# A change to a kernel

A Trainium2 kernel in raw Bass. Each change is traced through the code before it is run; then its result is given, and at the end why.

## The inputs

From the reference program:

~~~python
D_MODEL = 1024
BATCH = 1
SEQ = 256
DEPTH = 2
GRID_W = 64
CTX_LEN = 256
N_MIXERS = 2
N_RET_LAYERS = (DEPTH + 1) // 2
N_DIFF_LAYERS = DEPTH // 2
RET_HEADS = 4
RET_DK = D_MODEL // RET_HEADS
RET_DV = 2 * RET_DK
RET_CHUNK = 128
RET_IN = 2 * RET_HEADS * RET_DK + 3 * RET_HEADS * RET_DV
DIFF_HEADS = 8
DIFF_D = D_MODEL // (2 * DIFF_HEADS)
DIFF_Q_BLOCK = 128
FFN_HIDDEN = ((8 * D_MODEL // 3 + 127) // 128) * 128
CONV_W = 3
ROPE_BASE = 10000.0
EPS = 1e-6
DEPTH_2 = 1
HEAD_DIM = 64
N_HEADS_A = 8
N_HEADS_B = 8
D_A = N_HEADS_A * HEAD_DIM
D_B = N_HEADS_B * HEAD_DIM
N_IDX_HEADS = 8
IDX_DIM = 64
D_RNN = 512
N_RNN_BLOCKS = 8
RNN_BLOCK = D_RNN // N_RNN_BLOCKS
CONV_WIDTH = 4
LRU_C = 8.0
D_FF = 4 * D_MODEL
MOBA_BLOCK = 256
MOBA_TOPK = 3
DSA_MAX_TOPK = 256
Q_BLOCK = 128
N_BUCKETS = 32
MAX_DISTANCE = 128
N_BRANCHES = 3
N_ATTN_HEADS = N_HEADS_A + N_HEADS_B
NEG = -1e30
D_IN = sum(IN_SPLITS)
IN_OFFSETS = tuple(int(o) for o in np.cumsum(IN_SPLITS)[:-1])
def setup_inputs(seed=0):
    out = dict(first_inputs(seed))
    for name, value in second_inputs(seed + 1).items():
        if name != "x":
            out[name + "_2"] = value
    return out
def setup_inputs(seed=0):
    import zlib
    import numpy as np
    out = dict(_drawn_inputs(seed))
    spreads = {}
    factors = {'diff_lq1': 2.963,
     'diff_lk1': 4.29,
     'diff_lq2': 2.922,
     'diff_lk2': 3.953,
     'ffn_conv_b': 5.168,
     'b_r_2': 8.0,
     'b_i_2': 4.522}
    for name, (base, spread) in spreads.items():
        noise = np.random.default_rng([zlib.crc32(name.encode()), seed]).standard_normal(out[name].shape)
        drawn = base * np.exp(spread * noise) if base else spread * noise
        out[name] = __import__('jax').numpy.asarray(drawn.astype(out[name].dtype))
    for name, factor in factors.items():
        out[name] = (out[name] * factor).astype(out[name].dtype)
    return out
~~~

## The kernel

This version passes the check below. Parts that the changes do not touch are left out, as marked.

~~~python
import math
from contextlib import ExitStack
import numpy as np
import concourse.bass as bass
from concourse import mybir
ALU = mybir.AluOpType
ACT = mybir.ActivationFunctionType
AX = mybir.AxisListType
F32 = mybir.dt.float32
F32R = mybir.dt.float32r
BF16 = mybir.dt.bfloat16
P = 128
D = 1024
KD = D // P
SEQ, CTX = 256, 256
TOK = SEQ + CTX
# ... lines 17 to 20 left out
FT = FH // P
# ... lines 22 to 28 left out
UNIT = 1024
SLOTS = 4
# ... lines 31 to 40 left out
    half = width // 2
# ... lines 42 to 96 left out
    for k, q0, w, _ in blocks:
# ... lines 98 to 105 left out
class Track:
# ... lines 107 to 111 left out
    def mark(self, ins, sem):
        ins.then_inc(sem, 1)
        self.n[sem.name] = self.n.get(sem.name, 0) + 1
        self.last = sem
    def settle(self):
        if self.last is not None:
            self.eng.wait_ge(self.last, self.value(self.last))
    def enter(self, i, per):
        self.i, self.per, self.start = i, {s.name: c for s, c in per.items()}, dict(self.n)
    def leave(self, rounds):
        for name in set(self.n) | set(self.per):
            grown = self.n.get(name, 0) - self.start.get(name, 0)
            assert grown == self.per.get(name, 0), (name, grown, self.per.get(name, 0))
            self.n[name] = self.n.get(name, 0) + (rounds - 1) * grown
        self.i, self.per = None, {}
class Count:
# ... lines 128 to 131 left out
    def next(self):
        v = self.now()
        self.base += 1
        return v
    def enter(self, i, per):
        self.i, self.per, self.start = i, per, self.base
    def leave(self, rounds):
        assert self.base - self.start == self.per, (self.base, self.start, self.per)
        self.base += (rounds - 1) * self.per
        self.i = None
def ds(i, n):
    return slice(i, i + n) if isinstance(i, int) else bass.ds(i, n)
def build(nc, a, out):
    ctx = ExitStack()
    with ctx:
# ... lines 147 to 155 left out
        uh = sb("uh", [P, KD, TOK], F32R)
# ... lines 157 to 161 left out
        res = sb("res", [P, 4, D])
        junk = sb("junk", [P, D], BF16)
        ident = sb("ident", [P, P])
# ... lines 165 to 172 left out
        acol = sb("acol", [P, 2, 8])
        st = sb("st", [P, 80])
# ... lines 175 to 177 left out
        epsc = sb("epsc", [P, 1])
# ... lines 179 to 184 left out
        ps = ctx.enter_context(nc.psum_tensor("ps", [P, 8, 512], F32))
# ... lines 186 to 212 left out
        xn = area(8, 4, D)
# ... lines 214 to 219 left out
        first = [area(kb, UNIT) for kb in (0, 4, 40, 44, 54, 58, 71, 75)]
# ... lines 221 to 268 left out
        def mcols(k, c0, n):
            return mcol[:, layer[0], k, c0:c0 + n]
# ... lines 271 to 275 left out
        def pair_of(u, q):
            return u[:, 2 * q:2 * q + 2, 0:SEQ]
        def low_pair_of(u, q):
            return u[:, 2 * q:2 * q + 2, SEQ:TOK]
# ... lines 280 to 285 stand in the diff
            return 0 if (h, t) == ((1, 1) if i == LAST else (1, 0)) else 2
        def score_base(i, h, t, heads_q, heads_v):
            return heads_q if (i, h, t) == (LAST, 0, 0) else heads_v + score_bank(i, h, t)
        LAST = DH // 2 - 1
# ... lines 290 to 308 left out
        hi_done = sem("hi_done")
        lo_done = sem("lo_done")
        ak_hi, ak_lo = sem("ak_hi"), sem("ak_lo")
        unit_used = sem("unit_used")
        turned = sem("turned")
        act_evac = sem("act_evac")
        emptied = sem("emptied")
        act_own = sem("act_own")
        vec_own = sem("vec_own")
# ... lines 318 to 339 left out
        h_ready = sem("h_ready")
        rms_done = sem("rms_done")
# ... lines 342 to 344 left out
        u_half = sem("u_half")
        half_done, y_squared = sem("half_done"), sem("y_squared")
        u_high = sem("u_high")
        u_low = sem("u_low")
# ... lines 349 to 352 left out
        ffn_lin = sem("ffn_lin")
# ... lines 354 to 388 left out
        S_DIF = S_UP0 + 11 + 6
        S_UP1 = S_DIF + 8 + 2
# ... lines 391 to 393 left out
        def _(sp):
# ... lines 395 to 400 left out
            def load_unit(parts, j):
                pieces = parts(j)
                for dst, src in pieces:
                    sp.dma_start(dst, src).then_inc(raw_loaded[j], 32 // len(pieces))
# ... lines 405 to 420 left out
            sp.dma_start(res[:, 0:2, :], a["x"][0].rearrange("(t p) n -> p t n", p=P)).then_inc(rows_in[0], 16)
            sp.dma_start(res[:, 2:4, :], a["ctx"][0].rearrange("(t p) n -> p t n", p=P)).then_inc(rows_in[1], 16)
# ... lines 423 to 506 left out
        def _(pe):
            S, G, A = Count(), Count(), Count()
            def open_group():
                half = 4 * (G.base % 2)
                g = G.next()
                if not (isinstance(g, int) and g < 2):
                    pe.wait_ge(emptied, g - 1)
                return half
# ... lines 515 to 518 left out
            def units(fresh=False):
                s = S.next()
                for j in range(SLOTS):
                    pe.wait_ge(lo_done, s * SLOTS + (j + 1))
                    if fresh:
                        pe.wait_ge(u_low, SLOTS * (turned_norms[0] - 1) + (j + 1))
                    yield j
            def step_tokens(tiles, n=512, skip=lambda t: 0, fresh=False):
                hb = open_group()
                for j in units(fresh):
                    for k in range(2):
                        for t in tiles:
                            c = skip(t)
                            rh, rl = (w[:, j, k * n + c:(k + 1) * n] for w in (wh, wl))
                            f = 2 * j + k
                            mm = three(ps[:, hb + t, c:n], uh[:, f, t * P:(t + 1) * P], ul[:, f, t * P:(t + 1) * P],
                                       rh, rl, f == 0, f == KD - 1)
# ... lines 536 to 543 stand in the diff
                            if f:
                                pe.matmul(ps[:, hb + m, 0:SEQ], ll, uh[:, f, 0:SEQ], start=False, stop=False)
                            mm = pe.matmul(ps[:, hb + m, :], lh, uh[:, f, :], start=f == 0, stop=f == KD - 1)
                            if f == 0:
                                mm = pe.matmul(ps[:, hb + m, 0:SEQ], ll, uh[:, f, 0:SEQ], start=False, stop=False)
                    mm.then_inc(unit_used, 1)
            def ada_matmuls(n, u, src, bank):
# ... lines 551 to 562 left out
            def step_down(bank0, tiles, first, last, late=True, kt=None, half=False, src=None, finish=False, apart=False):
# ... lines 564 to 567 left out
                for p, some in enumerate(passes):
# ... lines 569 to 571 left out
                    for j in range(SLOTS):
# ... lines 573 to 585 left out
                        if p == len(passes) - 1:
                            mm.then_inc(unit_used, 1)
                        elif j == SLOTS - 1:
                            mm.then_inc(rows_done, 1)
            def finish_apart(bank0, tiles):
                for c in range(2):
                    for j in range(SLOTS):
# ... lines 593 to 595 left out
                        if c:
                            mm.then_inc(unit_used, 1)
                        elif j == SLOTS - 1:
                            mm.then_inc(half_done, 1)
            def turn_rows(batch, n, loads):
                pe.wait_ge(rows_loaded[batch], 16 * loads)
                begin_row()
                pe.transpose(ps[:, side, 0:n], rows[0:n, batch, :], ident[0:n, 0:n]).then_inc(turned, 1)
            row_groups = Count()
            def begin_row():
                G.next()
# ... lines 607 to 633 stand in the diff
            def all_emptied():
                pe.wait_ge(emptied, G.now())
            pe.wait_ge(ident_loaded, 16)
            def turn_part(tile0, xns, hb, tiles=range(2)):
                for t in tiles:
                    pe.wait_ge(xn_ready, tile0 + t + 1)
                    for f in range(KD):
                        mm = pe.transpose(normed_out(hb, f)[:, t * P:(t + 1) * P], xns[t][:, f * P:(f + 1) * P], ident[:, :])
# ... lines 642 to 656 left out
            def turn_table():
# ... lines 658 to 660 left out
                pe.matmul(ps[0:16, side, 0:384], tab, hot, start=True, stop=True).then_inc(turned, 1)
# ... lines 662 to 665 left out
            def dense_first(half):
                G.next()
                S.next()
                for j in range(SLOTS):
                    pe.wait_ge(lo_done, j + 1)
                    for z in range(2):
                        pe.wait_ge(part_low, 2 * j + z + 1 if j == 0 else 2 * j + 2)
                        for i in range(4):
# ... lines 674 to 680 left out
                            if z and i == 3:
                                mm.then_inc(unit_used, 1)
# ... lines 683 to 708 left out
            def dense_tokens(half):
                G.next()
                base = S.next() * SLOTS
                for j in range(SLOTS):
# ... lines 713 to 718 left out
                    mm.then_inc(unit_used, 1)
                    yield j
            def dense_qk(half):
                G.next()
                base = S.next() * SLOTS
                for j in range(SLOTS):
# ... lines 725 to 728 left out
                    mm.then_inc(unit_used, 1)
# ... lines 730 to 742 left out
            def turn_gate(q, half):
                pe.wait_ge(ada_taken, 5 + q)
                pe.transpose(ps[0:16, half + 3, 256:256 + P], gate_cols, ident[:, :]).then_inc(gate_turned, 1)
# ... lines 746 to 847 left out
            def project_rows(half, part):
                for s in range(RH):
                    x = A.next()
                    base = S.next() * SLOTS
                    for j in range(SLOTS):
# ... lines 853 to 860 left out
                        mm.then_inc(unit_used, 1)
# ... lines 862 to 885 left out
            def dense_features(half, passes=((0, TOK),), fresh=0):
# ... lines 887 to 890 left out
                for x, (c, n) in enumerate(passes):
                    for j in range(SLOTS):
                        pe.wait_ge(lo_done, base + j + 1)
                        if fresh:
                            pe.wait_ge(part_low, SLOTS * (fresh + x - 1) + j + 1)
# ... lines 896 to 901 left out
                        if x == len(passes) - 1:
                            mm.then_inc(unit_used, 1)
# ... lines 904 to 929 left out
            def project(nt, steps, late=True, src=None, half=False, kt=0, apart=False):
                halves = [open_group() for _ in range(nt // 2)]
# ... lines 932 to 946 left out
            def project_parts(x_half, c_half):
                bank0 = lambda t: (x_half, c_half)[t // 2] + 2 * (t % 2)
                x, base = A.next(), S.next() * SLOTS
                for tiles in ((0, 1), (2, 3)):
                    open_group()
                    for j in range(SLOTS):
# ... lines 953 to 958 left out
                        if tiles[0]:
                            mm.then_inc(unit_used, 1)
# ... lines 961 to 968 left out
                for tiles in ((0,), (1,), (2, 3)):
                    for j in range(SLOTS):
# ... lines 971 to 976 left out
                        if tiles[0] == 2:
                            mm.then_inc(unit_used, 1)
# ... lines 979 to 1044 left out
            def project_qk(i):
# ... lines 1046 to 1056 left out
                for x, tiles in enumerate(passes):
                    for j in range(SLOTS):
# ... lines 1059 to 1069 left out
                        if x == len(passes) - 1:
                            mm.then_inc(unit_used, 1)
                        yield SLOTS * x + j
            def project_v(i):
# ... lines 1074 to 1078 left out
                for j in units():
# ... lines 1080 to 1086 left out
                    mm.then_inc(unit_used, 1)
# ... lines 1088 to 1101 left out
            def heads_apart(units):
                for c in range(2):
                    for j in units:
# ... lines 1105 to 1107 left out
                        if c:
                            mm.then_inc(unit_used, 1)
                        elif j == units[-1]:
                            mm.then_inc(half_done, 1)
            def project_heads():
# ... lines 1113 to 1115 left out
                for s in range(2):
                    base = S.next() * SLOTS
                    for half in (range(0, 2), range(2, 4)):
                        apart = s == 1 and half[0] == 2
                        for z in ((0,), (1,)) if apart else ((0, 1),):
# ... lines 1121 to 1123 left out
                            for j in half:
# ... lines 1125 to 1133 left out
                                if 1 in z:
                                    mm.then_inc(unit_used, 1)
# ... lines 1136 to 1156 left out
            for k in project_heads():
# ... lines 1158 to 1165 left out
                    turn_dprob(LAST, 1, heads_v)
                    values(LAST, range(0, 1))
                elif k == 4:
                    values(LAST, range(1, 2))
# ... lines 1170 to 1176 stand in the diff
                step_features(fresh=True)
                step_features()
            S.leave(5)
            G.leave(5)
            step_features()
            project(2, 6, half=True, apart=True)
            turned_norms[0] += 1
            tiles_half = open_group()
            def turn_tile(t):
                n = 3 * turned_norms[0] - 2
                for f in range(KD):
                    if f % 4 == 0:
                        pe.wait_ge(xn_vec, n + 2 * t + f // 4)
                    mm = pe.transpose(ps[:, tiles_half + 2 * t + f // 4, (f % 4) * P:(f % 4 + 1) * P], xn[:, t, f * P:(f + 1) * P], ident[:, :])
                    if f % 4 == 3:
                        mm.then_inc(turned, 1)
            def mix_first():
# ... lines 1194 to 1200 stand in the diff
                            pe.wait_ge(lo_done, s * SLOTS + (j + 1))
                        if j in (0, 2):
                            pe.wait_ge(u_low, low + 2 * t + j // 2 + 1)
                        unit_h, unit_l = first_unit(j) if j < 3 else (wh[:, j, :], wl[:, j, :])
                        for k in range(2):
                            f = 2 * j + k
                            mm = three(ps[:, half + t, :], uh[:, f, t * P:(t + 1) * P], ul[:, f, t * P:(t + 1) * P],
                                       unit_h[:, k * 512:(k + 1) * 512], unit_l[:, k * 512:(k + 1) * 512], f == 0, f == KD - 1)
                        if t:
                            mm.then_inc(unit_used, 1)
# ... lines 1211 to 1216 left out
            def mix_step(kind, fresh=False):
# ... lines 1218 to 1220 left out
                for j in units(fresh):
# ... lines 1222 to 1235 left out
                    mm.then_inc(unit_used, 1)
                    yield j, 4 - half
            def other_emptied():
                pe.wait_ge(emptied, G.now() - 1)
# ... lines 1240 to 1373 left out
            def rows_by_tile(half, lh8, ll8, kt, first, last, done, apart=False):
                base = S.next() * SLOTS
                for t in range(2):
# ... lines 1377 to 1379 left out
                    for j in range(SLOTS):
# ... lines 1381 to 1385 left out
                        if t:
                            mm.then_inc(unit_used, 1)
# ... lines 1388 to 1390 left out
            def tile_apart(half, lh8, ll8, kt):
                for c in range(2):
                    for j in range(SLOTS):
                        mm = three(ps[:, half + 2 + c, :], lh8[:, kt + j, P:2 * P], ll8[:, kt + j, P:2 * P],
                                   wh[:, j, c * 512:(c + 1) * 512], wl[:, j, c * 512:(c + 1) * 512], False, j == SLOTS - 1)
                        if c:
                            mm.then_inc(unit_used, 1)
                        elif j == SLOTS - 1:
                            mm.then_inc(half_done, 1)
                        if (c, j) == (1, 0):
                            raw_half[0] = open_group()
                            turn_raw(0, range(KD))
# ... lines 1403 to 1405 left out
            def turn_raw(t, features):
                pe.wait_ge(h_ready, 7 + (t + features[0] // 4 if t else 0))
                for f in features:
                    mm = pe.transpose(raw_turned(raw_half[0], f)[:, t * P:(t + 1) * P], res[:, t, f * P:(f + 1) * P], ident[:, :])
# ... lines 1410 to 1416 stand in the diff
                    unit_h, unit_l = first_unit(j) if j < 3 else (wh[:, j, :], wl[:, j, :])
                    for k in range(2):
# ... lines 1419 to 1424 stand in the diff
                            mm = pe.matmul(ps[:, hb + m, :], unit_h[:, o], uh[:, f, :], start=f == 0, stop=f == KD - 1)
                            if f == 0:
                                mm = pe.matmul(ps[:, hb + m, 0:SEQ], unit_l[:, o], uh[:, f, 0:SEQ], start=False, stop=False)
                    mm.then_inc(unit_used, 1)
                    if j == 0:
                        pe.wait_ge(u_low, low + 4)
                        turn_raw(1, range(4, KD))
# ... lines 1432 to 1449 left out
            G.next()
            G.next()
            pe.wait_ge(mg_lo, 1)
            for t, j in rows_by_tile(half, ctx_h, ctx_l, 0, True, False, wo_rows):
                if (t, j) == (0, 1):
                    turn_merged(1, 4 - half)
                elif (t, j) == (0, 3):
# ... lines 1457 to 1463 stand in the diff
                G.enter(i, 2)
                step_features()
                step_features()
            S.leave(3)
            G.leave(3)
            project(2, 8, apart=True)
        @block.scalar
        def _(act):
            T = Track(act)
            W, S, Q = Count(), Count(), Count()
            par = Count()
            A = Count()
            norms = [0]
            def split(size=UNIT, late=None, n=0, units=range(SLOTS)):
                s = W.next() if units[-1] == SLOTS - 1 else W.now()
                if late:
                    A.next()
                for j in units:
                    act.wait_ge(raw_loaded[j], s * 32 + 32)
                    if not (isinstance(s, int) and s == 0):
                        act.wait_ge(unit_used, s * SLOTS + (j - SLOTS + 1))
                    T.mark(act.activation(wh[:, j, 0:size], raw[:, j, 0:size], ACT.Copy), hi_done)
                    if late:
                        T.mark(act.activation(ah[:, j, 0:n], late(j), ACT.Copy), ak_hi)
            def step_full():
# ... lines 1489 to 1491 left out
                act.wait_ge(unit_used, S.next() * SLOTS + SLOTS)
                return half
            def group_full():
                half = 4 * (par.base % 2)
                par.next()
                T.settle()
                act.wait_ge(turned, Q.next() + 1)
                return half
# ... lines 1500 to 1523 left out
            def split_rows(part, s, units):
                W.next() if units[-1] == SLOTS - 1 else None
                step = S_RETO + RH * part + s
                for j in units:
                    act.wait_ge(raw_loaded[j], step * 32 + 32)
                    act.wait_ge(unit_used, step * SLOTS + (j - SLOTS + 1))
                    T.mark(act.activation(wh[:, j, :], raw[:, j, :], ACT.Copy), hi_done)
                    o = part * SEQ
                    T.mark(act.activation(ah[:, j, o:o + SEQ], yt[:, 4 * s + j, o:o + SEQ], ACT.Copy), ak_hi)
# ... lines 1533 to 1538 stand in the diff
                        waits(t)
                    if T.last is not None:
                        T.settle()
                    T.mark(act.activation(junk[:, 0:width], src(t), ACT.Square, scale=float(width) ** -0.5,
                                          accum_out=st[:, cols[0] + t:cols[0] + t + 1]), act_own)
                T.settle()
                n = len(tiles)
                return act.activation(st[:, cols[1] + tiles[0]:cols[1] + tiles[0] + n],
                                      st[:, cols[0] + tiles[0]:cols[0] + tiles[0] + n], ACT.Sqrt, bias=epsc[:, 0:1])
# ... lines 1548 to 1557 left out
            def norm_first():
                rms_parts[0] += 1
                if rms_parts[0] > 1:
                    act.wait_ge(rstd_ready, rms_parts[0] - 1)
                T.mark(rms((0,), lambda t: res[:, t, :], D, (0, 4)), rms_done)
            def norm_second():
                rms_parts[0] += 1
                for c in range(2):
                    wait_residual(1 + c)
                    if c == 0:
                        act.wait_ge(rstd_ready, rms_parts[0] - 1)
                    square_half(res[:, 1, c * 512:c * 512 + 512], c, act_own)
                    if c == 0:
                        yield
                root_halves(rms_done)
            rms_parts = [0]
# ... lines 1574 to 1590 stand in the diff
            def start_late(src, n, done, signal=emptied):
                act.wait_ge(signal, done)
                T.settle()
                A.next()
                for j in range(SLOTS):
                    T.mark(act.activation(ah[:, j, 0:n], src(j), ACT.Copy), ak_hi)
            shift0 = [0]
            halves = [0]
            def shift(k, f):
                return 0.0 if shift0[0] is None else mcols(k, shift0[0] + f, 1)
# ... lines 1601 to 1677 left out
            for h in range(RH):
                def ahead(units):
# ... lines 1680 to 1692 left out
                for z in range(2):
                    T.mark(act.activation(dec[:, z, :], kdist[:, z, :], ACT.Exp,
                                          scale=lgt[:, 4, h + 4 * z:h + 4 * z + 1]), (act_own, decay_exp)[z])
# ... lines 1696 to 1751 left out
            def split_behind(units):
                s = W.next() if units[-1] == SLOTS - 1 else W.now()
                act.wait_ge(unit_used, S_DIF * SLOTS)
# ... lines 1755 to 1765 left out
            act.wait_ge(unit_used, (S_RETO + RH) * SLOTS)
# ... lines 1767 to 1798 left out
            def rows_full(part):
# ... lines 1800 to 1802 left out
                else:
                    act.wait_ge(unit_used, S.now() * SLOTS)
            def finish_rows():
# ... lines 1806 to 1808 left out
                T.mark(act.activation(junk[:, :], ps[:, hb:hb + 2, :], ACT.Square, scale=float(D) ** -0.5,
                                      accum_out=st[:, 0:1]), y_squared)
                T.settle()
                T.mark(act.activation(st[:, 4:5], st[:, 0:1], ACT.Sqrt, bias=epsc[:, 0:1]), act_evac)
                act.wait_ge(half_done, projections[0])
                square_half(ps[:, hb + 2, :], 0, y_squared)
                rows_full(1)
                square_half(ps[:, hb + 3, :], 1, y_squared)
# ... lines 1817 to 1824 stand in the diff
            F = Count()
            F0 = [11]
            def read_ffn(ft, n):
                p = par.base % 2
                hb = step_full()
                if n == SEQ:
                    T.mark(act.activation(low_parts[:, p, :, :], ps[:, hb:hb + 4, SEQ:TOK], ACT.Copy), act_evac)
                    act.wait_ge(ffn_summed, F.now() - F0[0] + 1)
                for m in range(2):
                    T.mark(act.activation(lin[:, p, m, 0:n], ps[:, hb + 2 + m, 0:n] if n == TOK else lin[:, p, m, SEQ:TOK], ACT.Identity,
                                          scale=conv_col(n, ft + (FT + m)), bias=conv_col(n, ft + (3 * FT + m))),
                           (act_own, ffn_lin)[m])
                act.wait_ge(ffn_conv, F.next() + 1)
                T.mark(act.activation(lin[:, p, :, 0:n], lin[:, p, :, 0:n], ACT.Silu), act_evac)
            first = par.now()
            for i in range(11):
                if i == 0:
                    act.wait_ge(unit_used, S_UP0 * SLOTS)
# ... lines 1843 to 1888 left out
            act.wait_ge(unit_used, S_DIF * SLOTS)
# ... lines 1890 to 1923 left out
            def square_values(i, heads=range(2)):
                for h in heads:
                    act.wait_ge(dvalued, 2 * i + h + 1)
                    for t in range(2):
                        o = 2 * h + t
                        T.settle()
                        T.mark(act.activation(junk[:, 0:P], ps[:, heads_v + value_bank(i, h), t * P:(t + 1) * P], ACT.Square,
                                              scale=shares(i, 2 * o), accum_out=st[:, 16 + o:17 + o]), act_own)
# ... lines 1932 to 1941 left out
            def take_dy(i, heads=range(2)):
# ... lines 1943 to 1945 left out
                T.mark(act.activation(ah8[:, k:k + n, :], ps[:, heads_v + turned_bank(i, heads[0]), o:o + n * SEQ].rearrange("p (h n) -> p h n", h=n), ACT.Copy,
                                      scale=lamt[:, 5:6]), dyt_hi)
# ... lines 1948 to 1993 left out
            split(units=range(0, 2))
            S.base += 2
            finish_rows()
# ... lines 1997 to 2013 stand in the diff
            read_ffn(20, SEQ)
            project(lambda k: hid2[:, k, :], SEQ, 11, hid_ready)
            roots_next()
            shift0[0] = None
            def split_first(step, units):
                act.wait_ge(lo_done, (step - 1) * SLOTS + 1)
                for j in units:
                    act.wait_ge(raw_loaded[j], W.now() * 32 + 32)
                    T.mark(act.activation(first_unit(j)[0], raw[:, j, :], ACT.Copy), hi_done)
            def tile_highs(t):
                cols = slice(t * P, (t + 1) * P)
                for b in range(2):
                    act.wait_ge(turned, Q.next() + 1)
# ... lines 2027 to 2077 left out
            def take_recurrent(z, half):
                dst, b0 = ((rt, BR0), (it, BI0))[z]
# ... lines 2080 to 2107 left out
            for m in range(4):
                T.mark(act.activation(xcv[:, m, :], xcp[:, m, :], ACT.Identity,
                                      scale=gcol[:, CW0 + 12 + m:CW0 + 13 + m], bias=gcol[:, CB0 + m:CB0 + m + 1]),
# ... lines 2111 to 2204 left out
            def raw_highs(features):
                for f in features:
                    act.wait_ge(turned, Q.next() + 1)
# ... lines 2208 to 2221 left out
            first = par.now()
# ... lines 2223 to 2259 left out
        def _(vec):
            T = Track(vec)
            W, S, Q, par, E = Count(), Count(), Count(), Count(), Count()
            norms = [0]
            def split(size=UNIT, late=None, n=0, units=range(SLOTS)):
                s = W.next() if units[-1] == SLOTS - 1 else W.now()
                x = A.next() if late else None
                for j in units:
                    vec.wait_ge(hi_done, s * SLOTS + (j + 1))
                    T.mark(vec.tensor_tensor(wl[:, j, 0:size], raw[:, j, 0:size], wh[:, j, 0:size], ALU.subtract), lo_done)
                    if late:
                        vec.wait_ge(ak_hi, x * SLOTS + (j + 1))
                        T.mark(vec.tensor_tensor(al[:, j, 0:n], late(j), ah[:, j, 0:n], ALU.subtract), ak_lo)
            def step_full():
# ... lines 2274 to 2276 left out
                vec.wait_ge(unit_used, S.next() * SLOTS + SLOTS)
                return half
            def group_full():
                half = 4 * (par.base % 2)
                par.next()
                T.settle()
                vec.wait_ge(turned, Q.next() + 1)
                return half
            def tick(sem):
                T.settle()
                T.mark(vec.memset(spare[:, :], 0.0), sem)
            def act_read():
                vec.wait_ge(act_evac, E.next() + 1)
# ... lines 2290 to 2292 left out
            def take_cols(dst, n):
                group_full()
                src = ps[:, side, 0:n]
                if len(dst.shape) == 3:
                    src = src.rearrange("p (a b) -> p a b", a=dst.shape[1])
# ... lines 2298 to 2340 left out
            def apply_odd(p, j, hb, x, k, shift0):
                if j == 0:
                    vec.wait_ge(part_turned, p + 1)
                f = 2 * j + 1
                T.mark(vec.tensor_scalar(x[:, f, :], normed_out(hb, f), acol[:, k, f:f + 1], mcols(k, shift0 + f, 1),
                                         ALU.mult, ALU.add), part_odd)
# ... lines 2347 to 2359 left out
            def split_rows(part, s, units):
                a = A.next() if units[-1] == SLOTS - 1 else A.now()
                w = W.next() if units[-1] == SLOTS - 1 else W.now()
                for j in units:
                    vec.wait_ge(hi_done, w * SLOTS + j + 1)
# ... lines 2365 to 2368 left out
            def norm_rows(t, parts):
                rms_parts[0] += 1
                vec.wait_ge(rms_done, rms_parts[0])
# ... lines 2372 to 2375 left out
            rms_parts, highs = [0], [0]
            whole, parted = (slice(0, D),), (slice(0, 512), slice(512, D))
            def row_scales(gain0, scale0):
                if scale0 is None:
                    ins = vec.tensor_copy(acol[:, 0, :], gcol[:, gain0:gain0 + 8])
                else:
                    ins = vec.scalar_tensor_tensor(out=acol[:, 0, :], in0=mcols(0, scale0, 8), scalar=1.0,
# ... lines 2383 to 2412 stand in the diff
            A = Count()
            def log_sigmoid():
                vec.wait_ge(decay_loaded, 32)
                own(vec.tensor_copy(lgt[:, 0, 8:12], gcol[:, LAM0:LAM0 + 4]))
# ... lines 2417 to 2510 left out
            def decay(tiles, half):
# ... lines 2512 to 2518 left out
                for n, (z, o, kt, q0, w, d0) in enumerate(todo):
                    src = ps[:, half, kt * SEQ + q0:kt * SEQ + q0 + w] if kt < 2 else ps[:, half + 3 - kt, q0:q0 + w]
# ... lines 2521 to 2538 left out
            for h in range(RH):
                def ahead(units):
# ... lines 2541 to 2628 left out
            F = Count()
# ... lines 2630 to 2652 left out
            def gate_y(b, t, o, done):
                squared[0] += 1
                vec.wait_ge(y_squared, squared[0])
                n = (o.stop - o.start) // 512
                T.settle()
                T.mark(vec.tensor_tensor(ytmp[:, t, o].rearrange("p (c n) -> p c n", c=n), ps[:, b:b + n, :],
                                         gb[:, 0, o].rearrange("p (c n) -> p c n", c=n), ALU.mult), done)
            def add_gated(t, parts):
# ... lines 2661 to 2663 left out
                for o in parts:
                    T.mark(vec.scalar_tensor_tensor(out=res[:, t, o], in0=ytmp[:, t, o], scalar=st[:, 8 + t:9 + t],
                                                    in1=res[:, t, o], op0=ALU.mult, op1=ALU.add), h_ready)
            def finish_rows(gain0, scale0):
# ... lines 2668 to 2675 stand in the diff
                norm_rows(1, parted)
            def read_ffn(ft, n):
                p = par.base % 2
                hb = step_full()
                seqs = n // SEQ
                if n == SEQ:
                    act_read()
                    T.mark(vec.tensor_tensor(lin[:, p, :, SEQ:TOK], ps[:, hb + 2:hb + 4, 0:SEQ], low_parts[:, p, 2:4, :], ALU.add), ffn_summed)
                    T.mark(vec.tensor_tensor(hid2[:, ds(ft, 2), :], ps[:, hb:hb + 2, 0:SEQ], low_parts[:, p, 0:2, :], ALU.add), emptied)
                vec.wait_ge(ffn_lin, F.next() + 1)
                views = [(lin[:, p, m, 0:n].rearrange("p (s n) -> p s n", s=seqs),
                          (ps[:, hb + 2 + m, 0:n] if n == TOK else lin[:, p, m, SEQ:TOK]).rearrange("p (s n) -> p s n", s=seqs)) for m in range(2)]
                for tap in (0, 2):
                    for m, (x, g) in enumerate(views):
                        o, i_ = (x[:, :, 1:SEQ], g[:, :, 0:SEQ - 1]) if tap == 0 else (x[:, :, 0:SEQ - 1], g[:, :, 1:SEQ])
                        T.mark(vec.scalar_tensor_tensor(out=o, in0=i_, scalar=conv_col(n, ft + (tap * FT + m)),
                                                        in1=o, op0=ALU.mult, op1=ALU.add),
                               ffn_conv if (tap, m) == (2, 1) else vec_own)
                    if tap == 0:
                        T.settle()
                act_read()
                if n == TOK:
                    T.mark(vec.tensor_tensor(hid[:, ds(ft, 2), :], lin[:, p, :, :], ps[:, hb:hb + 2, :], ALU.mult), emptied)
                else:
                    o = hid2[:, ds(ft, 2), :]
                    T.mark(vec.tensor_tensor(o, o, lin[:, p, :, 0:SEQ], ALU.mult), hid_ready)
            def split_ahead(units):
                s = W.next() if units[-1] == SLOTS - 1 else W.now()
                for j in units:
                    vec.wait_ge(hi_done, s * SLOTS + (j + 1))
# ... lines 2706 to 2750 left out
            for i in range(11):
                if i == 0:
                    vec.wait_ge(unit_used, S_UP0 * SLOTS)
# ... lines 2754 to 2800 left out
            vec.wait_ge(unit_used, S_DIF * SLOTS)
# ... lines 2802 to 2943 left out
            def split_first(units):
                for j in units:
                    vec.wait_ge(hi_done, W.now() * SLOTS + (j + 1))
                    h, l = first_unit(j)
                    T.mark(vec.tensor_tensor(l, raw[:, j, :], h, ALU.subtract), lo_done)
            def gained_rows(t):
                rms_parts[0] += 1
                vec.wait_ge(rms_done, rms_parts[0])
# ... lines 2952 to 2956 left out
            def tile_low(t, b):
                cols = slice(t * P, (t + 1) * P)
                highs[0] += 1
                vec.wait_ge(u_high, highs[0])
# ... lines 2961 to 3245 left out
            Q.base += 4
            def raw_lows(features):
                for f in features:
                    highs[0] += 1
# ... lines 3250 to 3259 stand in the diff
            rms_parts[0] += 2
            vec.wait_ge(rms_done, rms_parts[0])
            own(vec.tensor_scalar(st[:, 32:34], st[:, 30:32], EPS, None, ALU.add))
            own(vec.reciprocal(st[:, 34:36], st[:, 32:34]))
# ... lines 3264 to 3305 left out
            def by_root(t, parts):
                vec.wait_ge(rms_done, rms_parts[0] + 1 + t)
# ... lines 3308 to 3317 left out
            vec.wait_ge(unit_used, S.now() * SLOTS)
# ... lines 3319 to 3322 left out
        def _(pool):
            def load_rows(batch, parts):
                r = 0
                for v in parts:
                    n = int(np.prod(v.shape)) // P
                    src = bass.AP(v.tensor, v.offset, [[P, n], [1, P]])
                    pool.dma_start(rows[r:r + n, batch, :], src).then_inc(rows_loaded[batch], 16)
                    r += n
            def load_residual():
                pool.dma_start(res[:, 0:2, :], a["x"][0].rearrange("(t p) n -> p t n", p=P)).then_inc(residual_loaded, 16)
                pool.dma_start(res[:, 2:4, :], a["ctx"][0].rearrange("(t p) n -> p t n", p=P)).then_inc(residual_loaded, 16)
            pool.memset(c32[:, :, :], 0.0).then_inc(const_set, 1)
            pool.dma_start(ident[:, :], a["k_ident"]).then_inc(ident_loaded, 16)
            pool.dma_start(picks[:, :], a["k_pick"]).then_inc(pick_loaded, 16)
            pool.wait_ge(const_set, 1)
            pool.memset(epsc[:, :], EPS).then_inc(const_set, 1)
# ... lines 3339 to 3349 left out
            def load_gates(l, conds, part, gain):
                for c in range(conds):
                    pool.dma_start(gb[:, c, :], mods[l, c, part * D:(part + 1) * D].unsqueeze(0).to_broadcast([P, D])).then_inc(gate_loaded, 16)
                pool.dma_start(gn, a["norm_g"][l, gain].unsqueeze(0).to_broadcast([P, D])).then_inc(gate_loaded, 16)
            def load_mods(u):
# ... lines 3355 to 3358 left out
                pool.dma_start(aring[:, u % 2, :], a["ada_w"][l].rearrange("(k p) n -> k p n", p=P)[k][:, n * D:(n + 1) * D]).then_inc(ada_loaded[u % 2], 16)
# ... lines 3360 to 3372 left out
            for u in range(8 * len(MODS)):
# ... lines 3374 to 3378 left out
                if u == 57:
                    pool.wait_ge(unit_used, (S_RETO + 2) * SLOTS)
# ... lines 3381 to 3383 left out
                if u == 61:
                    pool.wait_ge(unit_used, S_UP0 * SLOTS + 1)
                    pool.wait_ge(ada_stored, 16 * 2)
                    load_gates(0, 2, 5, 3)
            store_gate(9)
            pool.wait_ge(ada_stored, 16 * 4)
            for z, name in enumerate(("diff_lq1", "diff_lq2", "diff_lk1", "diff_lk2")):
# ... lines 3391 to 3397 stand in the diff
            pool.wait_ge(unit_used, S_MIX * SLOTS + SLOTS)
            pool.wait_ge(zrow_stored, 16 * 16)
            for z, name in enumerate(("w_r_2", "w_i_2")):
                for half in range(2):
# ... lines 3402 to 3410 left out
            pool.wait_ge(unit_used, S_MUP * SLOTS + 1)
            pool.dma_start(gn, a["final_norm_g_2"].unsqueeze(0).to_broadcast([P, D])).then_inc(gain_loaded, 16)
# ... lines 3413 to 3425 left out
~~~

## The check

Each version is built for the chip and then run in the instruction-level simulator with its race detector on. The run must end, and the outputs must be finite and agree with the reference within bounds. A version can fail by a data race, a semaphore race, a deadlock, NaN or inf, wrong values, a read of memory that it has not written, or a refusal by the build. The simulator fills memory that was never written with NaN and refuses most reads of bytes that still belong to an earlier tile.

## Change 1, to the kernel above

~~~diff
--- before.py
+++ after.py
@@ -280,6 +280,8 @@
         normed = ptmp.rearrange("p b (c n) -> p (b c) n", c=2)
         def turned_tile(half, f, c0, c1):
             return ps[:, half + f % 4, c0:c1]
+        def norm_turned(half, f):
+            return ps[:, half + 2 * (f // 4) + f % 2, (f % 4 // 2) * SEQ:(f % 4 // 2 + 1) * SEQ]
         def raw_turned(half, f):
             return ps[:, half + f % 4, (f // 4) * SEQ:(f // 4 + 1) * SEQ]
         def score_bank(i, h, t):
@@ -536,8 +538,10 @@
                     mm.then_inc(unit_used, 1)
             def step_features(fresh=False):
                 hb = open_group()
-                for j in units(fresh):
+                for j in units():
                     for k in range(2):
+                        if fresh and (j == 0 or k == 0):
+                            pe.wait_ge(u_low, j + 2 if j else k + 1)
                         for m in range(4):
                             f = 2 * j + k
                             lh, ll = (w[:, j, k * 512 + m * P:k * 512 + (m + 1) * P] for w in (wh, wl))
@@ -607,27 +611,22 @@
                 if row_groups.next():
                     pe.wait_ge(emptied, row_groups.now() - 1)
             turned_norms = [0]
-            def turn_normed(ahead, first, second):
-                halves = [open_group()]
+            def turn_normed(ahead):
+                half = open_group()
                 turned_norms[0] += 1
-                def turn(half, t, f):
-                    return pe.transpose(turned_tile(halves[half], f, t * P, (t + 1) * P), xn[:, t, f * P:(f + 1) * P], ident[:, :])
-                n = 3 * turned_norms[0] - 2 + turned_norms[0] // 3
-                keep_clock(ps[:, halves[0] + 3, 384:TOK], ahead)
+                def turn(t, f):
+                    return pe.transpose(norm_turned(half, f)[:, t * P:(t + 1) * P], xn[:, t, f * P:(f + 1) * P], ident[:, :])
+                n = 3 * turned_norms[0] - 2
+                keep_clock(ps[:, half + 3, 384:TOK], ahead)
                 pe.wait_ge(xn_vec, n)
-                for f in range(4):
-                    turn(0, 0, f)
-                keep_clock(ps[:, halves[0] + 3, 384:TOK], first)
-                halves.append(open_group())
-                for f in range(4, KD):
-                    turn(1, 0, f)
-                keep_clock(ps[:, halves[0] + 3, 384:TOK], second)
+                for f in range(KD):
+                    turn(0, f)
                 for f in range(KD):
                     if f % 4 == 0:
                         pe.wait_ge(xn_vec, n + 1 + f // 4)
-                    mm = turn(f // 4, 1, f)
-                    if f % 2:
-                        mm.then_inc(turned, 1)
+                    mm = turn(1, f)
+                    if f % 4 == 3:
+                        mm.then_inc(turned, 2)
             def keep_clock(o, n):
                 for _ in range(n):
                     pe.matmul(o, ident[:, :], ident[:, :], start=True, stop=True)
@@ -1170,7 +1169,7 @@
                     turn_dy(LAST, range(0, 1))
                 elif k == 5:
                     turn_dy(LAST, range(1, 2))
-            turn_normed(18, 0, 0)
+            turn_normed(18)
             with pe.Fori(0, 5) as i:
                 S.enter(i, 2)
                 G.enter(i, 2)
@@ -1194,7 +1193,7 @@
                 g = G.next()
                 half = 4 * (g % 2)
                 pe.wait_ge(emptied, g - 1)
-                s, low = S.next(), SLOTS * (turned_norms[0] - 1)
+                s, low = S.next(), SLOTS * (turned_norms[0] - 1) + 1
                 for units_of, t in ((range(0, 3), 0), (range(0, 3), 1), (range(3, 4), 0), (range(3, 4), 1)):
                     for j in units_of:
                         if t == 0:
@@ -1410,7 +1409,7 @@
                     if t:
                         mm.then_inc(turned, 1)
             def step_raw(low):
-                hb = open_group()
+                hb = 4 * (G.next() % 2)
                 s = S.next()
                 for j in range(SLOTS):
                     pe.wait_ge(lo_done, s * SLOTS + (j + 1))
@@ -1419,6 +1418,8 @@
                         f = 2 * j + k
                         pe.wait_ge(u_low, low + f + 1)
                         for m in range(4):
+                            if (f, m) == (0, 3):
+                                pe.wait_ge(h_ready, 9)
                             o = slice(k * 512 + m * P, k * 512 + (m + 1) * P)
                             if f:
                                 pe.matmul(ps[:, hb + m, 0:SEQ], unit_l[:, o], uh[:, f, 0:SEQ], start=False, stop=False)
@@ -1457,7 +1458,7 @@
                     pe.wait_ge(mg_lo, 2)
             for _ in rows_by_tile(half, ctx_h, ctx_l, 4, False, True, rows_done, apart=True):
                 pass
-            step_raw(2 * SLOTS)
+            step_raw(2 * SLOTS + 1)
             step_features()
             with pe.Fori(0, 3) as i:
                 S.enter(i, 2)
@@ -1533,6 +1534,9 @@
             def roots_next():
                 T.settle()
                 T.mark(act.activation(st[:, 71:72], epsc[:, 0:1], ACT.Sqrt), act_own)
+            def silu_next():
+                T.settle()
+                T.mark(act.activation(st[:, 71:72], epsc[:, 0:1], ACT.Silu), act_own)
             def rms(tiles, src, width, cols, waits=None):
                 for t in tiles:
                     if waits:
@@ -1574,17 +1578,18 @@
             def prep():
                 norms[0] += 1
                 act.wait_ge(acol_ready, norms[0])
-                for q in range(SLOTS):
-                    if q % 2 == 0:
-                        hb = group_full()
-                    else:
-                        act.wait_ge(turned, Q.next() + 1)
-                    f = 2 * q
-                    T.mark(act.activation(normed[:, f, :], turned_tile(hb, f, 0, SEQ), ACT.Identity,
-                                          scale=acol[:, 0, f:f + 1], bias=shift(0, f)), act_own)
-                    halves[0] += 1
+                def feature(dst, f):
+                    return act.activation(dst, norm_turned(hb, f), ACT.Identity, scale=acol[:, 0, f:f + 1], bias=shift(0, f))
+                hb = group_full()
+                T.mark(feature(uh[:, 0, 0:SEQ], 0), u_high)
+                act.wait_ge(u_half, 1)
+                T.mark(feature(uh[:, 1, 0:SEQ], 1), u_high)
+                act.wait_ge(u_half, 2)
+                for q in range(1, SLOTS):
+                    act.wait_ge(turned, Q.next() + 1)
+                    T.mark(feature(normed[:, 2 * q, :], 2 * q), act_own)
                     T.settle()
-                    act.wait_ge(u_half, halves[0])
+                    act.wait_ge(u_half, q + 2)
                     T.mark(act.activation(pair_of(uh, q), pair_of(normed, q), ACT.Copy), u_high)
                     if q in (1, 2):
                         split(units=range(1 + q, 2 + q))
@@ -1817,8 +1822,9 @@
                 root_halves(act_evac)
                 wait_residual(0)
                 norm_first()
-                for _ in norm_second():
-                    pass
+                wait_residual(2)
+                rms_parts[0] += 1
+                T.mark(rms((1,), lambda t: res[:, t, :], D, (0, 4)), rms_done)
             def wait_residual(part):
                 act.wait_ge(h_ready, 3 * projections[0] - 2 + part)
             projections = [0]
@@ -1997,17 +2003,12 @@
             shift0[0] = 24
             prep()
             first = par.now()
-            with act.Fori(0, 5) as i:
-                for c, n in ((W, 2), (S, 2), (par, 2), (F, 2)):
-                    c.enter(i, n)
-                T.enter(i, {hi_done: 8, act_evac: 4, act_own: 2, ffn_lin: 2})
-                split()
-                read_ffn(i * 4, SEQ)
-                split()
-                read_ffn(i * 4 + 2, SEQ)
-            for c in (W, S, par, F):
-                c.leave(5)
-            T.leave(5)
+            for i in range(10):
+                split(units=range(0, 2))
+                if i == 0:
+                    silu_next()
+                split(units=range(2, 4))
+                read_ffn(2 * i, SEQ)
             split(units=range(0, 2))
             start_late(lambda j: hid2[:, j, :], SEQ, 2, hid_ready)
             split(units=range(2, 4))
@@ -2383,30 +2384,35 @@
                                                    in1=gcol[:, gain0:gain0 + 8], op0=ALU.add, op1=ALU.mult)
                 T.mark(ins, acol_ready)
             def prep(scale0):
-                def apply_odd(q, hb):
-                    f = 2 * q + 1
-                    T.mark(vec.tensor_scalar(normed[:, f, :], turned_tile(hb, f, 0, SEQ), acol[:, 0, f:f + 1],
-                                             mcols(0, scale0 - 8 + f, 1) if scale0 is not None else 0.0, ALU.mult, ALU.add), u_half)
-                def low(q):
+                def feature(f):
+                    T.mark(vec.tensor_scalar(normed[:, f, :], norm_turned(hb, f), acol[:, 0, f:f + 1],
+                                             mcols(0, scale0 - 8 + f, 1), ALU.mult, ALU.add), u_half)
+                def low(src, dst):
                     highs[0] += 1
+                    vec.wait_ge(u_high, highs[0])
                     T.settle()
-                    vec.wait_ge(u_high, highs[0])
-                    T.mark(vec.tensor_tensor(low_pair_of(uh, q), pair_of(normed, q), pair_of(uh, q), ALU.subtract), u_low)
+                    T.mark(vec.tensor_tensor(dst[1], src, dst[0], ALU.subtract), u_low)
+                def low_pair(q):
+                    low(pair_of(normed, q), (pair_of(uh, q), low_pair_of(uh, q)))
+                def low_one(f):
+                    low(normed[:, f, :], (uh[:, f, 0:SEQ], uh[:, f, SEQ:TOK]))
                 hb = group_full()
-                apply_odd(0, hb)
+                feature(1)
+                vec.wait_ge(u_high, highs[0] + 1)
+                feature(0)
+                low_one(0)
+                vec.wait_ge(u_high, highs[0] + 1)
                 vec.wait_ge(turned, Q.next() + 1)
-                apply_odd(1, hb)
-                low(0)
-                vec.wait_ge(u_high, highs[0] + 1)
-                tick(emptied)
-                low(1)
-                hb = group_full()
-                apply_odd(2, hb)
+                feature(3)
+                low_one(1)
                 vec.wait_ge(turned, Q.next() + 1)
-                apply_odd(3, hb)
-                low(2)
+                feature(5)
+                low_pair(1)
+                vec.wait_ge(turned, Q.next() + 1)
+                feature(7)
+                low_pair(2)
                 split(units=range(2, 3))
-                low(3)
+                low_pair(3)
                 tick(emptied)
                 split(units=range(3, 4))
             layer[0] = 0
@@ -2668,8 +2674,8 @@
                 row_scales(gain0, scale0)
                 half = 4 * (par.next() % 2)
                 gate_y(half, 0, whole[0], vec_own)
+                gate_y(half + 2, 1, parted[0], vec_own)
                 add_gated(0, whole)
-                gate_y(half + 2, 1, parted[0], vec_own)
                 gate_y(half + 3, 1, parted[1], emptied)
                 add_gated(1, parted)
                 norm_rows(0, whole)
@@ -3250,10 +3256,11 @@
                     vec.wait_ge(u_high, highs[0])
                     T.mark(vec.scalar_tensor_tensor(out=uh[:, f, SEQ:TOK], in0=raw_turned(raw_half, f), scalar=acol[:, 0, f:f + 1], in1=uh[:, f, 0:SEQ],
                                                     op0=ALU.mult, op1=ALU.subtract), u_low)
-            raw_lows(range(4))
+            raw_lows(range(2))
             vec.wait_ge(unit_used, S.now() * SLOTS)
             add_plain(1, 1, 1)
             tick(emptied)
+            raw_lows(range(2, 4))
             raw_lows(range(4, KD))
             tick(emptied)
             split(units=range(3, 4))
@@ -3391,7 +3398,7 @@
                 pool.dma_start(lamq[:, z, :], a[name].to_broadcast([P, DD])).then_inc(kdif_loaded, 16)
             pool.wait_ge(unit_used, S_DIF * SLOTS + 1)
             load_gates(1, 1, 2, 1)
-            pool.wait_ge(unit_used, S_UP1 * SLOTS + 1)
+            pool.wait_ge(unit_used, (S_UP1 + 4) * SLOTS + 1)
             load_gates(1, 1, 5, 3)
             pool.wait_ge(lo_done, (S_MIX - 1) * SLOTS + 1)
             pool.dma_start(gn, a["norm_mix_g_2"].to_broadcast([P, D])).then_inc(gain_loaded, 16)
~~~

### Trace

1. The hunks, in order.
- `norm_turned(half, f)`: feature f sits in bank half+2*(f//4)+f%2, columns (f%4//2)*256 onward.
- `step_features(fresh)`: `u_low` waits become 1, 2 for unit 0 and j+2 for later units.
- `turn_normed(ahead)`: one group instead of two; `turned` rises by 2 after f=3 and after f=7 of tile 1. The call site follows.
- `mix_first` and `step_raw` get u_low offsets one higher.
- `step_raw` drops the `open_group` wait and adds `h_ready` 9 before (f, m) == (0, 3).
- Scalar: `silu_next`, a new `prep`, a whole-row second norm in `finish_rows`, and the FFN `Fori` unrolled to ten Python trips.
- Vector: a new `prep`, `add_gated(0)` moved behind `gate_y(half + 2)`, `raw_lows` divided around `add_plain(1, 1, 1)`.
- Pool: the second `load_gates` waits for (S_UP1+4)*SLOTS+1.

2. Group counts. `turn_normed` takes one group fewer, vector `prep` calls `group_full` once and `tick(emptied)` once, and scalar `prep` calls `group_full` once. All three parities move by one together. The first `step_features` gets group g+1 and waits for emptied g, so the projection half is emptied by `gate_y(half + 3, 1, parted[1], emptied)` before it is overwritten.

3. Counts of `turned`. The producer gives 2+2=4. Scalar waits Q0+1, +2, +3, +4; vector the same. Values +1 and +2 follow f=3; +3 and +4 follow f=7. Features 0..3 are in half+0 and half+1, 4..7 in half+2 and half+3, so consumers of the first batch read banks that TensorE has left. `keep_clock` writes half+3, columns 384:512, before the transposes into it on the same queue. The Trainium skill's overview says that compute semaphores increment by 1. Does a step of 2 break that? Every wait is a greater-or-equal test with one producer, so the arithmetic holds; the printed lines show no builder refusal, and a small risk stays.

4. `prep`, banks. Scalar reads f0 (half+0) while vector reads f1 (half+1): apart. Vector's `feature(0)` waits for u_high 1, after scalar left half+0. Scalar's f1 waits for `u_half` 1, after vector left half+1. Scalar's f2 in half+0 comes after `act.wait_ge(u_half, 2)`, that is after `feature(0)`. Vector's `feature(3)` in half+1 comes after u_high 2. From there scalar reads only half+0/half+2 and vector only half+1/half+3. No two engines share a bank at one time.

5. `prep`, data and cycles. u_half: f1, f0, f3, f5, f7 give 1..5; scalar waits 1, 2, then q+2 = 3, 4, 5. u_high: f0, f1, pairs 1..3 give 1..5; the five lows wait highs 1..5. `low_one(1)` reads normed 1 and uh 1 after u_high 2 and a settle on u_half 3. `low_pair(1)` settles on u_half 4, which covers feature 3; normed 2 is covered because scalar settles before the pair copy. `low_pair(2)` settles on u_half 5, covering features 5 and 7. Can it lock? Feature 3 needs u_high 2, which scalar posts after u_half 1 only; feature 5 follows `low_one(1)`; feature 7 follows `low_pair(1)`, needing u_high 3, which needs u_half 3. Scalar's unit 2 and 3 splits need `raw_loaded` and the previous step's `unit_used`. The chain advances.

6. Is the early write `feature(uh[:, 0, 0:SEQ], 0)` a hazard against older readers of uh? It follows `turned`, which follows older matmuls in program order and vector's `xn_vec`. The value differs from vector's by rounding at most, and the low part is vector's normed minus the stored high, so the sum stays right.

7. u_low downstream. `prep` now gives 5 instead of 4. `step_features(fresh)`: f0 waits 1, f1 waits 2, units 1..3 wait 3, 4, 5, which match `low_one(0)`, `low_one(1)` and the pairs. `mix_first`: low = 4*1+1 = 5, up to 9. `step_raw(2 * SLOTS + 1)`: low = 9. `units(fresh)` keeps the old formula; whether `mix_step` is called with fresh is in left-out lines, but `mix_first` already waits to 9 ahead on the same queue.

8. `step_raw`. The group is the half of the third projection: tile 0 in banks 0 and 1, tile 1 in 2 and 3. `turn_raw(0, ...)` waits h_ready 7, and tile 1's first features wait 8; bank 3 is read by `add_plain(1, 1, 1)`. Matmuls m=0..2 at f=0 follow u_low low+1, which rests on those turned features. m=3 waits h_ready 9, the value `turn_raw` itself uses for columns 512 on, so that bank has been read. Vector posts low+1 and low+2, then waits only for the earlier step's `unit_used`, adds, ticks, then posts low+3 and low+4. TensorE needs low+1, h_ready 9, low+2, low+4 in that order. No cycle. `turn_raw(1, range(4, KD))` still waits low+4 before rewriting the raw banks.

9. `finish_rows`. Vector's y_squared order stays t0, half+2, half+3. Does holding `add_gated(0)` behind squared 2 lock? Scalar reaches that square after `half_done`, which TensorE posts without h_ready. ytmp is settled by vec_own. Scalar's norm of tile 1 waits h_ready 3p, so both column halves and the reads for y are done; it writes st 1 and st 5. The removed rstd_ready wait guarded tile 0's reads; tile 0's root is in st 4, a different column. Which column `norm_rows(1)` reads is left out; `rms` with (0, 4) places tile t at 4+t, the pattern that the y code shows too. The rms_parts count still rises by one.

10. FFN loop. Ten trips of `split` in two parts call W.next once each, and `read_ffn(2 * i, SEQ)` covers 0..18 as before; F, S and par grow by ten. `silu_next` settles, then writes st 71, the spare column of `roots_next`.

11. Pool. The gate load comes later, so earlier readers are safer. Step S_UP1+4 lies inside the eleven-step FFN. Where vector waits for `gate_loaded` is left out; a wait ahead of its loop would lock, but no printed line shows one.

12. Weighing. No printed line gives a race, a cycle or a miscount. The riskiest new access is the matmul into hb+3 without the group wait, closed by `pe.wait_ge(h_ready, 9)`; next is the cross-read of f0 and f1, closed by the u_half and u_high handshakes. What remains are left-out lines: the gate wait, the norm column, and the increment of 2. The forecast is that the version passes.

Verdict before the run: it passes the check (chance of passing: 77 in 100).

### Result

The version passed the check. It also gave the right result on a Trainium2 chip.

## Why change 1 passed

A near version failed with a data race:

~~~text
PsumBankConflict: PSUM bank conflict (core 0): DVE READ(ps) and the earlier PE WRITE(ps) both use PSUM bank 3, partitions 0-31, and nothing orders them: the earlier instruction is PE instruction #5400 and engine DVE is only synchronized with PE instructions through #5398.
Prior Instruction I-6846 :  PE Matmult out=[dt.float32@ps_set+1920:[[4096, 128], [1, 128]]] in=[dt.float32@ident_set:[[128, 128], [1, 128]], dt.float32@arena_set+3968:[[20224, 128], [1, 128]]] start_tensor_calc=True stop_tensor_calc=True is_transpose=True tile_size=(128, 128) tile_position=(0, 0)  update:S[turned]++1
[cut]
~~~

From that version to this one:

~~~diff
--- before.py
+++ after.py
@@ -626,6 +626,6 @@
                         pe.wait_ge(xn_vec, n + 1 + f // 4)
                     mm = turn(1, f)
-                    if f % 2 and f > 1:
-                        mm.then_inc(turned, 2 if f == 3 else 1)
+                    if f % 4 == 3:
+                        mm.then_inc(turned, 2)
             def keep_clock(o, n):
                 for _ in range(n):
~~~

It could most easily have broken in `turn_normed`, which packs two features into each bank, one in each column half: `norm_turned` puts features 4 and 6 in half+2, and 5 and 7 in half+3. `prep` reads feature 5 after the third count of `turned` and feature 7 after the fourth. The line `if f % 4 == 3:` with `mm.then_inc(turned, 2)` posts both counts only with tile 1's transpose of feature 7, so TensorE has left half+2 and half+3 before either reader enters. The first two counts come with feature 3, when TensorE moves on from half+0 and half+1.

The near version posted the third count at f=5 and the fourth at f=7. The Vector engine, released by the third count, could read feature 5 in half+3 while feature 7 was still being written there. The message agrees: the write at `ps_set+1920` is 3*512+384, feature 7's tile 1 columns in bank 3. The reader is synchronized only through #5398, two PE instructions before #5400. That the reader is `feature(5)` is likely, since the message does not name it.

The columns are disjoint. The deciding rule is the Trainium skill's PSUM page: TensorE writing and VectorE reading one bank × quadrant at once collide, whatever the address. The message enforces it.

The trace in hindsight. The forecast was right. Step 3 decided it: "+3 and +4 follow f=7", against waits Q0+1 to Q0+4. It drew the bank conclusion aloud only for the first batch, and step 12 named other accesses as riskiest. The run settles the doubt about an increment of 2 on TensorE. It also clears the doubts resting on left-out lines: the column that `norm_rows` reads in step 9, the vector's gate wait in step 11, and any fresh `mix_step` caller in step 7.

To carry over. When transposes are repacked so that two features share a PSUM bank, check that each semaphore count releasing a reader comes after the last TensorE write to that whole bank, not just after the write of the columns read, or that TensorE waits for that reader before it writes the bank again, as it does ahead of `turn_raw(1, range(4, KD))`.
